# A change to a kernel

A Trainium2 kernel in Tile. Each change is traced through the code before it is run; then its result is given, and at the end why.

## The inputs

From the reference program:

~~~python
D_MODEL = 1024
BATCH = 1
SEQ = 512
DEPTH = 2
CHUNK = 64
Q_BLOCK = 128
N_A = DEPTH // 2
N_B = DEPTH - N_A
ALPHA = (2.0 * DEPTH) ** 0.25
BETA = (8.0 * DEPTH) ** -0.25
A_HEAD_DIM = 64
A_HEADS = D_MODEL // A_HEAD_DIM
LORA_W = 64
LORA_A = 64
LORA_G = 128
GN_EPS = 64e-5
B_HEAD_DIM = 64
B_HEADS = D_MODEL // (2 * B_HEAD_DIM)
SUBLN_EPS = 1e-5
REL_BUCKETS = 32
REL_MAX_DIST = 128
D_FF = 4 * D_MODEL
LN_EPS = 1e-5
kernel_name = "rwkv7_diffattn_yoco_deepnorm"
_drawn_inputs = setup_inputs
def setup_inputs(seed: int = 0) -> dict:
    key = jax.random.key(seed)
    ks = iter(jax.random.split(key, 40))
    d = D_MODEL
    f32 = jnp.float32
    def nrm(shape, s):
        return jax.random.normal(next(ks), shape, f32) * s
    x = jax.random.normal(next(ks), (BATCH, SEQ, d), f32)
    a_mu = jax.random.uniform(next(ks), (N_A, 6, d), f32)
    a_w_r = nrm((N_A, d, d), d ** -0.5)
    a_w_k = nrm((N_A, d, d), d ** -0.5)
    a_w_v = nrm((N_A, d, d), BETA * d ** -0.5)
    a_w_o = nrm((N_A, d, d), BETA * d ** -0.5)
    a_w0 = jax.random.uniform(next(ks), (N_A, d), f32, -6.0, 1.0)
    a_w1 = nrm((N_A, d, LORA_W), d ** -0.5)
    a_w2 = nrm((N_A, LORA_W, d), 0.5 * LORA_W ** -0.5)
    a_a0 = nrm((N_A, d), 0.1)
    a_a1 = nrm((N_A, d, LORA_A), d ** -0.5)
    a_a2 = nrm((N_A, LORA_A, d), 0.5 * LORA_A ** -0.5)
    a_g1 = nrm((N_A, d, LORA_G), d ** -0.5)
    a_g2 = nrm((N_A, LORA_G, d), LORA_G ** -0.5)
    a_k_k = 0.85 + nrm((N_A, d), 0.05)
    a_k_a = 1.0 + nrm((N_A, d), 0.05)
    a_r_k = nrm((N_A, A_HEADS, A_HEAD_DIM), 0.1)
    a_lnx_g = 1.0 + nrm((N_A, d), 0.05)
    a_lnx_b = nrm((N_A, d), 0.01)
    b_w_kv = jnp.concatenate([nrm((d, d), d ** -0.5), nrm((d, d), BETA * d ** -0.5)], axis=1)
    b_w_q = nrm((N_B, d, d), d ** -0.5)
    b_lam = nrm((N_B, 4, B_HEAD_DIM), 0.1)
    b_subln_g = 1.0 + nrm((N_B, 2 * B_HEAD_DIM), 0.05)
    b_w_o = nrm((N_B, d, d), BETA * d ** -0.5)
    rel_bias = nrm((REL_BUCKETS, B_HEADS), 0.5)
    mlp_w1 = nrm((DEPTH, d, D_FF), BETA * d ** -0.5)
    mlp_w2 = nrm((DEPTH, D_FF, d), BETA * D_FF ** -0.5)
    ln_g = 1.0 + nrm((DEPTH, 2, d), 0.05)
    ln_b = nrm((DEPTH, 2, d), 0.01)
    return {"x": x, "a_mu": a_mu, "a_w_r": a_w_r, "a_w_k": a_w_k, "a_w_v": a_w_v,
            "a_w_o": a_w_o, "a_w0": a_w0, "a_w1": a_w1, "a_w2": a_w2, "a_a0": a_a0,
            "a_a1": a_a1, "a_a2": a_a2, "a_g1": a_g1, "a_g2": a_g2, "a_k_k": a_k_k,
            "a_k_a": a_k_a, "a_r_k": a_r_k, "a_lnx_g": a_lnx_g, "a_lnx_b": a_lnx_b,
            "b_w_kv": b_w_kv, "b_w_q": b_w_q, "b_lam": b_lam, "b_subln_g": b_subln_g,
            "b_w_o": b_w_o, "rel_bias": rel_bias, "mlp_w1": mlp_w1, "mlp_w2": mlp_w2,
            "ln_g": ln_g, "ln_b": ln_b}
def setup_inputs(seed=0):
    import zlib
    import numpy as np
    out = dict(_drawn_inputs(seed))
    spreads = {}
    factors = {'a_w1': 8.0,
     'a_w2': 8.0,
     'a_a0': 6.934,
     'a_k_k': 20.461,
     'a_k_a': 5.46,
     'a_lnx_g': 5.964,
     'a_lnx_b': 34.443,
     'b_lam': 8.0,
     'b_subln_g': 4.683}
    for name, (base, spread) in spreads.items():
        noise = np.random.default_rng([zlib.crc32(name.encode()), seed]).standard_normal(out[name].shape)
        drawn = base * np.exp(spread * noise) if base else spread * noise
        out[name] = __import__('jax').numpy.asarray(drawn.astype(out[name].dtype))
    for name, factor in factors.items():
        out[name] = (out[name] * factor).astype(out[name].dtype)
    return out
~~~

## The kernel

This version passes the check below. Parts that the changes do not touch are left out, as marked.

~~~python
import math
from contextlib import ExitStack
import concourse.bass as bass
import concourse.tile as tile
from concourse import mybir
from concourse._compat import with_exitstack
F32 = mybir.dt.float32
F32R = mybir.dt.float32r
I32 = mybir.dt.int32
AF = mybir.ActivationFunctionType
ALU = mybir.AluOpType
AX = mybir.AxisListType
PSUM = bass.MemoryType.PSUM
DRAM = bass.MemoryType.DRAM
P = 128
D = 1024
T = 512
NT = T // P
NK = D // P
CH = 64
NCH = T // CH
HD = 64
NPAIR = 8
WCOL = 256
# ... lines 25 to 30 left out
SCALE = HD ** -0.5
# ... lines 32 to 35 left out
C_B2 = 384
C_SM = 386
C_J = 898
NCST = 898 + 128
V_MU, V_W0, V_A0, V_KK, V_KA, V_RK, V_LG, V_LB = 0, 6, 7, 8, 9, 10, 11, 12
NVEC = 13
class Trunk:
    def __init__(self, ctx, tc, a):
        self.ctx, self.tc, self.nc, self.a = ctx, tc, tc.nc, a
        self.n = 0
    def pool(self, name, bufs=1, side=None, space=None, ctx=None):
        kw = {}
        if side is not None:
            kw["side"] = side
        if space is not None:
            kw["space"] = space
        if space is None:
            kw["reuse_waits"] = "tile"
        return (ctx or self.ctx).enter_context(self.tc.tile_pool(name=name, bufs=bufs, **kw))
    def t(self, pool, tag, shape, dt=F32, bufs=None):
        self.n += 1
        kw = {} if bufs is None else {"bufs": bufs}
        return pool.tile(list(shape), dt, tag=tag, name=f"{tag}_{self.n}", **kw)
    def mul(self, eng, out, in0, in1):
        return eng.tensor_tensor(out=out, in0=in0, in1=in1, op=ALU.mult)
    def rsqrt(self, pool, tag, v, shape, bufs=4):
        nc = self.nc
        y = self.t(pool, tag, shape, bufs=bufs)
        w = self.t(pool, tag, shape, bufs=bufs)
        nc.vector.tensor_scalar(out=y.bitcast(I32), in0=v.bitcast(I32), scalar1=-0.5,
                                scalar2=1597463007.0, op0=ALU.mult, op1=ALU.add)
        for _ in range(3):
            nc.vector.tensor_tensor(out=w, in0=y, in1=y, op=ALU.mult)
            nc.vector.scalar_tensor_tensor(out=w, in0=w, scalar=-0.5, in1=v, op0=ALU.mult, op1=ALU.mult)
            nc.vector.scalar_tensor_tensor(out=y, in0=w, scalar=1.5, in1=y, op0=ALU.add, op1=ALU.mult)
        return y
    def split(self, hi, lo, src, lo_eng=None):
        self.nc.scalar.copy(out=hi, in_=src)
        (lo_eng or self.nc.vector).tensor_tensor(out=lo, in0=src, in1=hi, op=ALU.subtract)
    def weight(self, src, lo_eng=None):
        hi = self.t(self.wp, "whi", [P, NK, WCOL], F32R)
        lo = self.t(self.wp, "wlo", [P, NK, WCOL], F32R)
        h = NK // 2
        for i in range(2):
            s = self.t(self.ws, "wst", [P, h, WCOL])
            self.nc.sync.dma_start(out=s.rearrange("p k c -> p (k c)"), in_=src[:, i * h * WCOL:(i + 1) * h * WCOL])
            self.split(hi[:, i * h:(i + 1) * h], lo[:, i * h:(i + 1) * h], s, lo_eng)
        return hi, lo
    def mm3(self, ps, lhs, rhs, first, last):
        (lh, ll), (rh, rl) = lhs, rhs
        mm = self.nc.tensor.matmul
        mm(ps, lh, rh, start=first, stop=False)
        mm(ps, lh, rl, start=False, stop=False)
        mm(ps, ll, rh, start=False, stop=last)
    def dbg(self, name, ap):
        d = self.a.get("dbg", {})
        if name in d:
            self.nc.sync.dma_start(out=d[name], in_=ap)
    def setup(self):
        nc, a = self.nc, self.a
        cp = self.pool("const")
        self.cp = cp
        self.cst = self.t(cp, "cst", [P, NCST])
        self.cv = self.t(cp, "cv", [P, NVEC, NK])
        nc.sync.dma_start(out=self.cv, in_=a["cvec"])
        nc.sync.dma_start(out=self.cst, in_=a["cst"])
        self.ident = self.cst[:, C_ID:C_ID + P]
        self.dr = self.pool("dr", space=DRAM)
    def wunit(self, src, kh, lo_eng=None):
# ... lines 105 to 113 stand in the diff
        V, S, G, PE = nc.vector, nc.scalar, nc.gpsimd, nc.tensor
        cst, cv = self.cst, self.cv
        self.kD = self.t(self.dr, "kD", [NPAIR, P, T])
# ... lines 117 to 122 stand in the diff
        self.psA = self.ctx.enter_context(tc.tile_pool(name="psA", bufs=2, space=PSUM))
        psA = self.psA
        with ExitStack() as ph:
            psE = self.pool("psE", 2, space=PSUM, ctx=ph)
            psB = self.pool("psB", 4, space=PSUM, ctx=ph)
            lp = self.pool("lora", 1, ctx=ph)
            ip = self.pool("inv", 1, ctx=ph)
# ... lines 130 to 138 stand in the diff
            cka = self.t(lp, "cka", [P, NK])
            V.tensor_scalar(out=cka, in0=cv[:, V_KA, :], scalar1=-1.0, scalar2=1.0, op0=ALU.mult, op1=ALU.add)
            nka = self.t(lp, "nka", [P, NK])
            V.tensor_scalar_mul(nka, cv[:, V_KA, :], -1.0)
# ... lines 143 to 156 stand in the diff
                nc.sync.dma_start(out=xt[:, 2 * c:2 * c + 2, 1:T + 1], in_=a["xT"][:, 2 * c:2 * c + 2, :])
                nc.sync.dma_start(out=l1[:, 2 * c:2 * c + 2, :], in_=a["l1"][:, 2 * c:2 * c + 2, :])
# ... lines 159 to 183 stand in the diff
                    self.split(his[c], los[c], tmp)
                return his, los
            def proj_T(m, src):
                ps = [self.t(psA, "a", [P, T]) for _ in range(2)]
                for kh in range(2):
                    w = self.wunit(src, kh, G)
                    for h in range(2):
                        for k in range(4):
                            kk = 4 * kh + k
                            self.mm3(ps[h], tuple(z[:, k, h * P:(h + 1) * P] for z in w), (m[0][kk], m[1][kk]),
                                     kk == 0, kk == NK - 1)
                return ps
            mk = mix(2)
            pss = self.t(psB, "ch", [P, T])
# ... lines 198 to 218 stand in the diff
                ps = [self.t(psA, "a", [P, 2, WCOL]) for _ in range(2)]
                for kh in range(2):
                    w = self.wunit(a["wv"][g], kh, G)
                    for tt in range(NT):
                        for k in range(4):
                            kk = 4 * kh + k
# ... lines 225 to 239 stand in the diff
                g, q = p // 2, p % 2
                if q == 0:
                    start(g)
                gd = grp[g]
                gd[q] = el[p]
                self.amat(psE, q, gd)
                for half in range(2):
                    r0 = 64 * q + 32 * half
# ... lines 248 to 265 stand in the diff
            amat(1)
# ... lines 267 to 300 stand in the diff
        self.acc = [self.t(rp, f"acc{i}", [P, D]) for i in range(NT)]
        self.xh = [self.t(rp, f"xh{i}", [P, 4, T], F32R) for i in range(2)]
        self.xl = [self.t(rp, f"xl{i}", [P, 4, T], F32R) for i in range(2)]
        for i in range(NT):
            nc.sync.dma_start(out=self.acc[i], in_=a["x"][i * P:(i + 1) * P, :])
        with ExitStack() as ph:
            yp = self.pool("yT", 1, ctx=ph)
            yhi, ylo = [], []
            for p in range(NPAIR):
                yt = self.t(yp, "yt", [P, NT, P], bufs=3)
                nc.sync.dma_start(out=yt.rearrange("p a b -> p (a b)"), in_=self.yD[p])
                hi = self.t(yp, "yh", [P, NT, P], F32R, bufs=NPAIR)
                lo = self.t(yp, "yl", [P, NT, P], F32R, bufs=NPAIR)
                self.split(hi, lo, yt)
                yhi.append(hi)
                ylo.append(lo)
            self.outproj(a["wo"], yhi, ylo)
        self.ln(0)
    def amat(self, psA, q, gd):
        nc, cst = self.nc, self.cst
        PE = nc.tensor
        d = gd[q]
        ru, rv = slice(64 * q, 64 * q + 64), slice(64 - 64 * q, 128 - 64 * q)
        ra = gd["ra"][q]
        nat = gd["nat"][:, q]
        mask = cst[:, C_MASK:C_MASK + P].unsqueeze(1).to_broadcast([P, 4, P])
        for h in range(2):
            hs = slice(64 * h, 64 * h + 64)
            nc.sync.dma_start(out=ra[ru, h], in_=d["ar"][hs].rearrange("p c a t -> p c (a t)"))
            nc.sync.dma_start(out=gd["pc"][ru, h], in_=d["pc"][hs])
            for b in range(2):
                ps = self.t(psA, "e", [P, 4, P])
                cs = slice(4 * b, 4 * b + 4)
                for c in range(4):
                    PE.matmul(ps[:, c, :], d["bk"][hs, 4 * b + c].rearrange("p a t -> p (a t)"),
                              d["ar"][hs, 4 * b + c].rearrange("p a t -> p (a t)"), start=True, stop=True)
                nc.vector.tensor_tensor(out=gd["ab"][ru, h, cs, :], in0=ps[ru], in1=mask[ru], op=ALU.mult)
                nc.scalar.copy(out=ra[rv, h, cs, :], in_=ps[rv])
                self.mul(nc.gpsimd, ra[rv, h, cs, :], ra[rv, h, cs, :], mask[rv])
        for b in range(2):
            ps = self.t(psA, "e", [P, 4, P])
# ... lines 342 to 363 stand in the diff
        for s in range(31):
            n, m = 31 - s, s // 2 + 1
            tm = self.t(ip, "gtm", [P, 144], bufs=2)
            tmv = tm[:, 0:m * n].rearrange("p (i t) -> p i t", t=n)
            gv = GU[:, 0:m, s + 1:32]
            V.tensor_tensor(out=tmv, in0=GU[:, 0:m, s:s + 1].to_broadcast([P, m, n]),
                            in1=NU[:, s:s + 1, s + 1:32].to_broadcast([P, m, n]), op=ALU.mult)
# ... lines 371 to 397 stand in the diff
        cs = sg
        V.tensor_tensor_scan(cs, cst[:, C_SM:C_SM + T], sg, 0.0, ALU.mult, ALU.add)
# ... lines 400 to 409 stand in the diff
        V.scalar_tensor_tensor(out=rnb, in0=k32, scalar=nkk[:, p:p + 1], in1=rnb, op0=ALU.mult, op1=ALU.mult)
        ar = self.t(ep, "ar", [P, NCH, 2, CH], bufs=1)
        self.mul(G, ar[:, :, 0, :], c3(rnb), E1[:, :, 0:CH])
        bk = self.t(ep, "bk", [P, NCH, 2, CH], bufs=1)
        self.mul(G, rnb, rnb, av)
        V.tensor_tensor(out=bk[:, :, q, :], in0=c3(rnb), in1=c3(Ei), op=ALU.mult)
        V.tensor_scalar(out=av, in0=av, scalar1=nka[:, p:p + 1], scalar2=cka[:, p:p + 1], op0=ALU.mult, op1=ALU.add)
        V.tensor_tensor(out=k32, in0=k32, in1=av, op=ALU.mult)
# ... lines 418 to 513 stand in the diff
            for tt in range(NT):
                ps = self.t(self.psA, "a", [P, T])
                for k in range(NK):
                    self.mm3(ps[:, 0:WCOL], (yhi[k][:, tt, :], ylo[k][:, tt, :]), (w[0][:, k, :], w[1][:, k, :]),
                             k == 0, k == NK - 1)
                o = self.acc[tt][:, g * WCOL:(g + 1) * WCOL]
                self.nc.vector.scalar_tensor_tensor(out=o, in0=o, scalar=ALPHA, in1=ps[:, 0:WCOL], op0=ALU.mult, op1=ALU.add)
    def ln(self, i, final=False):
        nc, a = self.nc, self.a
        V, S, G, PE = nc.vector, nc.scalar, nc.gpsimd, nc.tensor
        with self.tc.tile_pool(name=f"ln{i}", bufs=1, reuse_waits="tile") as lp:
            gb = self.t(lp, "gb", [P, 2, D])
            nc.sync.dma_start(out=gb[:, 0, :], in_=a["lng"][i:i + 1, :].to_broadcast([P, D]))
            nc.sync.dma_start(out=gb[:, 1, :], in_=a["lnb"][i:i + 1, :].to_broadcast([P, D]))
            for tt in range(NT):
                x = self.acc[tt]
                st = self.t(lp, "st", [P, 2, 6], bufs=2)
                for j in range(2):
                    V.bn_stats(out=st[:, j, :], in_=x[:, j * T:(j + 1) * T])
                mv = self.t(lp, "mv", [P, 2], bufs=2)
                V.bn_aggr(out=mv, in_=st)
                v = self.t(lp, "ve", [P, 1], bufs=2)
                V.tensor_scalar_add(v, mv[:, 1:2], LN_EPS)
                r = self.rsqrt(lp, "lr", v, [P, 1])
                V.tensor_scalar(out=x, in0=x, scalar1=mv[:, 0:1], scalar2=r, op0=ALU.subtract, op1=ALU.mult)
                V.tensor_tensor(out=x, in0=x, in1=gb[:, 0, :], op=ALU.mult)
                V.tensor_tensor(out=x, in0=x, in1=gb[:, 1, :], op=ALU.add)
                if final:
                    nc.sync.dma_start(out=a["out"][tt * P:(tt + 1) * P, :], in_=x)
                    continue
                for j in range(2):
                    ps = self.t(self.psA, "a", [P, 4, P])
                    for c in range(4):
                        PE.transpose(ps[:, c, :], x[:, (4 * j + c) * P:(4 * j + c + 1) * P], self.ident)
                    self.split(self.xh[j][:, :, tt * P:(tt + 1) * P], self.xl[j][:, :, tt * P:(tt + 1) * P], ps)
    def xk(self, k):
        return self.xh[k // 4][:, k % 4, :], self.xl[k // 4][:, k % 4, :]
    def proj_T(self, w, c0, ps):
        for k in range(NK):
            self.mm3(ps, (w[0][:, k, c0:c0 + P], w[1][:, k, c0:c0 + P]), self.xk(k), k == 0, k == NK - 1)
    def mlp(self, l):
        nc, a = self.nc, self.a
        V, S, G = nc.vector, nc.scalar, nc.gpsimd
        with ExitStack() as ph:
            hp = self.pool("h", 1, ctx=ph)
            for grp in range(4):
                hs = []
                for j in range(4):
                    w = self.weight(a["m1"][l, 4 * grp + j])
                    for f in range(2):
                        ps = self.t(self.psA, "a", [P, T])
                        self.proj_T(w, f * P, ps)
                        r = self.t(hp, "r", [P, T], bufs=3)
                        S.activation(out=r, in_=ps, func=AF.Relu)
                        hh = self.t(hp, "hh", [P, T], F32R, bufs=16)
                        hl = self.t(hp, "hl", [P, T], F32R, bufs=16)
                        S.activation(out=hh, in_=r, func=AF.Square)
                        self.mul(G, r, r, r)
                        V.tensor_tensor(out=hl, in0=r, in1=hh, op=ALU.subtract)
                        hs.append((hh, hl))
                for n in range(4):
                    w = self.weight(a["m2"][l, grp, n])
                    for tt in range(NT):
                        ps = self.t(self.psA, "a", [P, T])
                        for k in range(NK):
                            self.mm3(ps[:, 0:WCOL], tuple(z[:, tt * P:(tt + 1) * P] for z in hs[k]),
                                     (w[0][:, k, :], w[1][:, k, :]), k == 0, k == NK - 1)
                        o = self.acc[tt][:, n * WCOL:(n + 1) * WCOL]
                        V.scalar_tensor_tensor(out=o, in0=o, scalar=ALPHA if grp == 0 else 1.0, in1=ps[:, 0:WCOL],
                                               op0=ALU.mult, op1=ALU.add)
    def attention(self):
        nc, a = self.nc, self.a
        V, S, G, PE = nc.vector, nc.scalar, nc.gpsimd, nc.tensor
        with ExitStack() as ph:
            ap = self.pool("att", 1, ctx=ph)
            psT = self.pool("psT", 2, space=PSUM, ctx=ph)
# ... lines 590 to 594 left out
            for c0, c1 in ((0, 512), (512, 640)):
                ps = self.t(self.psA, "a", [P, T])
                PE.matmul(ps[0:8, 0:c1 - c0], rb, oh[:, c0:c1], start=True, stop=True)
                V.tensor_copy(out=bv[:, c0:c1], in_=ps[0:8, 0:c1 - c0])
            bD = self.t(self.dr, "bD", [8, 640])
            nc.sync.dma_start(out=bD, in_=bv)
            lm = self.t(ap, "lm", [P, 4, HD])
            nc.sync.dma_start(out=lm.rearrange("p a d -> p (a d)"), in_=a["lam"].to_broadcast([P, 4 * HD]))
            lq = self.t(ap, "lq", [P, 2, HD])
            V.tensor_tensor(out=lq, in0=lm[:, 0::2, :], in1=lm[:, 1::2, :], op=ALU.mult)
            le = self.t(ap, "le", [P, 2])
            V.tensor_reduce(out=le, in_=lq, axis=AX.X, op=ALU.add)
            S.activation(out=le, in_=le, func=AF.Exp)
            nl = self.t(ap, "nl", [P, 1])
            V.scalar_tensor_tensor(out=nl, in0=le[:, 0:1], scalar=-1.0, in1=le[:, 1:2], op0=ALU.mult, op1=ALU.add)
# ... lines 610 to 617 left out
            for g in range(4):
# ... lines 619 to 638 left out
                for f in range(2):
# ... lines 640 to 642 left out
                    src = bD[h, 256:512]
# ... lines 644 to 650 left out
                    ss = self.t(ap, "ss", [P, NT], bufs=2)
                    for qb in range(NT):
# ... lines 653 to 673 left out
                        pt = self.t(psT, "t", [P, NT, P])
# ... lines 675 to 684 left out
                    rs = self.rsqrt(ap, "ar", ss, [P, NT])
                    orow = self.t(ap, "or", [P, NT, P], bufs=2)
                    pt = self.t(psT, "t", [P, NT, P])
# ... lines 688 to 691 left out
                    hi = self.t(ap, "yh", [P, NT, P], F32R, bufs=NPAIR)
                    lo = self.t(ap, "yl", [P, NT, P], F32R, bufs=NPAIR)
# ... lines 694 to 708 left out
def layout(inp):
    import numpy as np
    f = {k: np.asarray(v) for k, v in inp.items()}
    def cols(w):
# ... lines 713 to 724 left out
    l1 = np.concatenate([f["a_w1"][0], f["a_a1"][0], f["a_g1"][0]], axis=1)
# ... lines 726 to 740 left out
    cst = np.zeros((P, NCST), np.float32)
# ... lines 742 to 774 left out
~~~

## The check

Each version is built for the chip and then run in the instruction-level simulator with its race detector on. The run must end, and the outputs must be finite and agree with the reference within bounds. A version can fail by a data race, a semaphore race, a deadlock, NaN or inf, wrong values, a read of memory that it has not written, or a refusal by the build. The simulator fills memory that was never written with NaN and refuses most reads of bytes that still belong to an earlier tile. Tile gives a tile its slot at its first write; tiles of one tag take their slots in the order in which the code first writes them, while other ready work may be reordered; a deadlock over slots is found when the kernel is built. The race detector takes semaphore waits and drains, with what follows from them, as order. Queue order serves between TensorE's matmuls and transposes, except in the row-tile case below; on another engine it does not order a compute instruction's write after an earlier compute instruction's read, whatever the distance. It also counts as data races, when nothing orders them, two engines on one PSUM bank and 32-partition quadrant, reads included; two matmuls from different row tiles of one tiling mode into one bank and quadrant; and two Pool instructions in which different Q7 cores both read or both write the same 16 partitions, the cores being counted from each operand's start partition. A wait on an engine's compute instruction covers its earlier compute instructions. Most reads of SBUF or PSUM bytes last written under another tensor's name are refused, padding included.

## Change 1, to the kernel above

~~~diff
--- before.py
+++ after.py
@@ -105,9 +105,11 @@
         h = NK // 2
         hi = self.t(self.wp, "whi", [P, h, WCOL], F32R)
         lo = self.t(self.wp, "wlo", [P, h, WCOL], F32R)
-        s = self.t(self.ws, "wst", [P, h, WCOL])
-        self.nc.sync.dma_start(out=s.rearrange("p k c -> p (k c)"), in_=src[:, kh * h * WCOL:(kh + 1) * h * WCOL])
-        self.split(hi, lo, s, lo_eng)
+        for i in range(0, h, 2):
+            s = self.t(self.ws, "wst", [P, 2, WCOL])
+            k0 = kh * h + i
+            self.nc.sync.dma_start(out=s.rearrange("p k c -> p (k c)"), in_=src[:, k0 * WCOL:(k0 + 2) * WCOL])
+            self.split(hi[:, i:i + 2], lo[:, i:i + 2], s, lo_eng)
         return hi, lo
     def rwkv(self):
         nc, a, tc = self.nc, self.a, self.tc
@@ -117,6 +119,7 @@
         self.rD = self.t(self.dr, "rD", [NPAIR, P, T])
         self.vD = self.t(self.dr, "vD", [T, D])
         self.rnD = self.t(self.dr, "rnD", [16, T])
+        self.ssD = self.t(self.dr, "ssD", [16, T])
         nbD = self.t(self.dr, "nbD", [4, 2, 2, 16, 32, 32])
         gbD = self.t(self.dr, "gbD", [4, 2, 2, 16, 32, 32])
         self.yD = self.t(self.dr, "yD", [NPAIR, P, T])
@@ -130,9 +133,9 @@
             ep = self.pool("ew", 1, ctx=ph)
             ar_ = self.pool("arena", 12, ctx=ph)
             wx = ph.enter_context(ExitStack())
-            self.ws = self.pool("ws1", 2, side="right", ctx=wx)
-            self.wp = self.pool("wp1", 2, side="right", ctx=wx)
-            xc = wx.enter_context(ExitStack())
+            self.ws = self.pool("ws1", 3, ctx=wx)
+            self.wp = self.pool("wp1", 2, ctx=wx)
+            xc = ph.enter_context(ExitStack())
             xp = self.pool("xp", 1, side="right", ctx=xc)
             cvh = self.t(lp, "cvh", [P, 2, NK])
             S.activation(out=cvh, in_=cv[:, V_W0:V_A0 + 1, :], func=AF.Copy, scale=0.5)
@@ -143,14 +146,15 @@
             nkk = self.t(lp, "nkk", [P, NK])
             V.tensor_scalar_mul(nkk, cv[:, V_KK, :], -1.0)
             self.hg = self.t(lp, "hg", [P, T])
-            self.hw = self.t(lp, "hw", [64, T])
-            self.ha = self.t(lp, "ha", [64, T])
+            self.hwa = self.t(lp, "hwa", [P, T])
             self.cc = (cvh, cka, nka, nkk)
             cvm = self.t(lp, "cvm", [P, 6, NK])
             V.tensor_scalar(out=cvm, in0=cv[:, V_MU:V_MU + 6, :], scalar1=-1.0, scalar2=1.0, op0=ALU.mult, op1=ALU.add)
             def big(shape, dt=F32):
                 return self.t(ar_, "big", shape, dt)
             l1 = big([P, NK, 256])
+            lts = [big([P, 4, T]) for _ in range(2)]
+            lts = [t[:, j] for t in lts for j in range(4)]
             xt = self.t(xp, "xt", [P, NK, T + 1])
             V.memset(xt[:, :, 0:1], 0.0)
             for c in range(4):
@@ -159,25 +163,27 @@
             pw = self.t(psB, "ch", [P, T])
             pa = self.t(psB, "ch", [P, T])
             pg = self.t(psB, "ch", [P, T])
+            n = 0
             for c in range(NK):
                 x0 = xt[:, c, 1:T + 1]
-                xx = self.t(xp, "tmp", [P, T], bufs=4)
+                xx = lts[c % 2]
                 G.tensor_tensor(out=xx, in0=xt[:, c, 0:T], in1=x0, op=ALU.subtract)
-                for i, ps, c0, m in ((1, pw, 0, 64), (4, pa, 64, 64), (5, pg, 128, 128)):
-                    mx = self.t(xp, "tmp", [P, T], bufs=4)
+                for i, ps, c0, r in ((1, pw, 0, slice(0, 64)), (4, pa, 64, slice(64, P)), (5, pg, 128, slice(0, P))):
+                    mx = lts[2 + n % 6]
+                    n += 1
                     V.scalar_tensor_tensor(out=mx, in0=xx, scalar=cv[:, V_MU + i, c:c + 1], in1=x0,
                                            op0=ALU.mult, op1=ALU.add)
-                    PE.matmul(ps[0:m, :], l1[:, c, c0:c0 + m], mx, start=(c == 0), stop=(c == NK - 1))
+                    PE.matmul(ps[r, :], l1[:, c, c0:c0 + r.stop - r.start], mx, start=(c == 0), stop=(c == NK - 1))
+            S.activation(out=self.hwa[0:64], in_=pw[0:64, :], func=AF.Tanh)
             S.activation(out=self.hg, in_=pg, func=AF.Sigmoid)
-            S.activation(out=self.hw, in_=pw[0:64, :], func=AF.Tanh)
-            S.copy(out=self.ha, in_=pa[0:64, :])
+            S.copy(out=self.hwa[64:P], in_=pa[64:P, :])
             def mix(i):
                 his = [big([P, 4, T], F32R) for _ in range(2)]
                 los = [big([P, 4, T], F32R) for _ in range(2)]
                 his = [his[c // 4][:, c % 4, :] for c in range(NK)]
                 los = [los[c // 4][:, c % 4, :] for c in range(NK)]
                 for c in range(NK):
-                    tmp = self.t(xp, "tmp", [P, T], bufs=4)
+                    tmp = self.t(xp, "tmp", [P, T], bufs=3)
                     S.activation(out=tmp, in_=xt[:, c, 1:T + 1], func=AF.Copy, scale=cvm[:, i, c:c + 1])
                     V.scalar_tensor_tensor(out=tmp, in0=xt[:, c, 0:T], scalar=cv[:, V_MU + i, c:c + 1], in1=tmp,
                                            op0=ALU.mult, op1=ALU.add)
@@ -198,21 +204,24 @@
             for g in range(4):
                 for h, ps in enumerate(proj_T(mk, a["wk"][g])):
                     p = 2 * g + h
-                    ev = self.t(ip, "ev", [P, T], bufs=2)
+                    ev = self.t(self.ws, "ev", [P, T], bufs=2)
                     V.tensor_copy(out=ev, in_=ps)
                     nc.sync.dma_start(out=self.kD[p], in_=ev)
-                    sq = self.t(xp, "tmp", [P, T], bufs=4)
+                    sq = self.t(ep, "rnb", [P, T])
                     S.activation(out=sq, in_=ps, func=AF.Square, scale=cv[:, V_KK, p:p + 1])
                     PE.matmul(pss[0:16, :], cst[:, C_SEL + 16 * p:C_SEL + 16 * p + 16], sq,
                               start=(p == 0), stop=(p == NPAIR - 1))
             mr = mix(0)
-            ss = self.t(ip, "nu", [16, T])
-            V.tensor_scalar_max(ss, pss[0:16, :], 1e-24)
-            rn = self.rsqrt(ip, "ev", ss, [16, T], 2)
-            nc.sync.dma_start(out=self.rnD, in_=rn)
+            ss = self.t(ep, "rnb", [P, T])
+            V.tensor_scalar_max(ss[0:16], pss[0:16, :], 1e-24)
+            s8 = self.t(lp, "s8", [P, CH])
+            nc.sync.dma_start(out=self.ssD, in_=ss[0:16])
+            nc.sync.dma_start(out=s8, in_=self.ssD.rearrange("h (c t) -> (h c) t", t=CH))
+            rn = self.rsqrt(lp, "rn", s8, [P, CH], 2)
+            nc.sync.dma_start(out=self.rnD.rearrange("h (c t) -> (h c) t", t=CH), in_=rn)
             def r_proj(g):
                 for h, ps in enumerate(proj_T(mr, a["wr"][g])):
-                    ev = self.t(ip, "ev", [P, T], bufs=2)
+                    ev = self.t(self.ws, "ev", [P, T], bufs=2)
                     S.copy(out=ev, in_=ps)
                     nc.sync.dma_start(out=self.rD[2 * g + h], in_=ev)
             def v_proj(g):
@@ -225,15 +234,15 @@
                             self.mm3(ps[tt // 2][:, tt % 2, :], (mv[0][kk][:, tt * P:(tt + 1) * P], mv[1][kk][:, tt * P:(tt + 1) * P]),
                                      (w[0][:, k, :], w[1][:, k, :]), kk == 0 and tt % 2 == 0, kk == NK - 1 and tt % 2 == 1)
                 for i in range(2):
-                    vr = self.t(ip, "ev", [P, 2, WCOL], bufs=2)
+                    vr = self.t(self.ws, "ev", [P, 2, WCOL], bufs=2)
                     S.copy(out=vr, in_=ps[i])
                     nc.sync.dma_start(out=self.vD[2 * i * P:(2 * i + 2) * P, g * WCOL:(g + 1) * WCOL].rearrange("(b p) c -> p b c", p=P),
                                       in_=vr)
             grp, el = {}, {}
             def start(g):
                 grp[g] = {"ab": big([P, 2, NCH, P]), "ra": [big([P, 2, NCH, P]) for _ in range(2)],
-                          "nat": big([P, 2, NCH, P]), "gt": self.t(lp, "gt", [P, 16, 32], bufs=3),
-                          "pc": self.t(lp, "gpc", [P, 2, NCH], bufs=3)}
+                          "nat": big([P, 2, NCH, P]), "pc": self.t(lp, "gpc", [P, 2, NCH], bufs=3),
+                          "bon": self.t(lp, "bon", [P, NCH, 2], bufs=4)}
             def elem(p):
                 el[p] = self.elementwise(ep, lp, p, psE)
             def amat(p):
@@ -248,18 +257,13 @@
                     nc.sync.dma_start(out=nbD[g, q, half].rearrange("u s t -> s u t"),
                                       in_=gd["ab"].rearrange("p h c t -> p (h c) t")[r0:r0 + 32, :, 32 * half:32 * half + 32])
             def inv(g):
-                gd = grp[g]
-                self.inverse(ip, nbD[g], gbD[g])
-                for q in range(2):
-                    for half in range(2):
-                        r0 = 64 * q + 32 * half
-                        nc.sync.dma_start(out=gd["gt"][r0:r0 + 32], in_=gbD[g, q, half].rearrange("u s t -> s u t"))
+                self.inverse(ip, psE, nbD[g], gbD[g], grp[g])
             r_proj(0)
             elem(0)
             r_proj(1)
             mv = mix(3)
             xc.close()
-            cm = self.pool("cm", 1, side="right", ctx=wx)
+            cm = self.pool("cm", 1, side="right", ctx=ph)
             amat(0)
             elem(1)
             v_proj(0)
@@ -267,34 +271,31 @@
             inv(0)
             r_proj(2)
             r_proj(3)
-            def step(g, c):
-                gd = grp[g]
-                for q in range(2):
-                    if c == 0:
-                        gd[q]["yr"] = self.t(cm, "yr", [P, NT, P], bufs=4)
-                        gd[q]["sv"] = self.vload(cm, 0, 2 * g + q, True)
-                    self.chunk(psB, cm, c, g, q, gd)
             def early(p):
                 elem(p)
                 amat(p)
-            def fin(g):
-                for q in range(2):
-                    self.finish(cm, lp, psE, 2 * g + q, grp[g][q])
             early(2)
             early(3)
             v_proj(1)
             inv(1)
             v_proj(2)
             v_proj(3)
-            plan = {4: [lambda: early(4)],
-                    5: [lambda: early(5)], 6: [lambda: inv(2)], 8: [lambda: fin(0), lambda: early(6)],
-                    9: [lambda: early(7)], 10: [lambda: inv(3)], 12: [lambda: fin(1)], 16: [lambda: fin(2)], 20: [lambda: fin(3)]}
-            for st in range(21):
+            wx.close()
+            cm2 = self.pool("cm2", 1, ctx=ph)
+            early(4)
+            early(5)
+            inv(2)
+            first = (0, 2, 4, 10)
+            plan = {8: [lambda: early(6), lambda: early(7), lambda: inv(3)]}
+            for st in range(first[3] + NCH + 1):
                 for f in plan.get(st, []):
                     f()
                 for g in range(4):
-                    if 0 <= st - 4 * g < NCH:
-                        step(g, st - 4 * g)
+                    c = st - first[g]
+                    if 0 <= c < NCH:
+                        self.chunk(psB, cm, c, g, grp[g])
+                    if c == NCH:
+                        self.finish(cm2, lp, psE, g, grp[g])
         rp = self.pool("res", 1)
         self.ws = self.pool("ws", 4, side="right")
         self.wp = self.pool("wp", 2, side="right")
@@ -342,22 +343,24 @@
             for c in range(4):
                 PE.matmul(ps[:, c, :], d["bk"][:, 4 * b + c].rearrange("p a t -> p (a t)"), d["dg"][:, 4 * b + c], start=True, stop=True)
             nc.scalar.copy(out=nat[:, 4 * b:4 * b + 4], in_=ps)
-        d["ra"], d["nat"] = ra, nat
-    def vload(self, sp, c, p, zero=False):
-        rv = slice(64 - 64 * (p % 2), 128 - 64 * (p % 2))
-        ru = slice(64 * (p % 2), 64 * (p % 2) + 64)
-        t = self.t(sp, "uv", [P, 2, 2, HD], bufs=9)
-        src = self.vD[c * CH:(c + 1) * CH, p * P:(p + 1) * P]
-        for i in range(2):
-            self.nc.sync.dma_start(out=t[rv, i].rearrange("p h d -> p (h d)"), in_=src)
-        if zero:
-            self.nc.vector.memset(t[ru, 0], 0.0)
-        return t
-    def inverse(self, ip, nbD, gbD):
+        S = slice(64 * q, 64 * q + 64)
+        nc.scalar.copy(out=gd["bon"][S], in_=d["bon"][S])
+    def vload(self, cm, c, g):
+        r = []
+        for q in range(2):
+            rv = slice(64 - 64 * q, 128 - 64 * q)
+            t = self.t(cm, "uv", [P, 2, HD], bufs=12)
+            self.nc.sync.dma_start(out=t[rv].rearrange("p h d -> p (h d)"),
+                                   in_=self.vD[c * CH:(c + 1) * CH, (2 * g + q) * P:(2 * g + q + 1) * P])
+            if c == 0:
+                self.nc.vector.memset(t[64 * q:64 * q + 64], 0.0)
+            r.append(t)
+        return r
+    def inverse(self, ip, psE, nbD, gbD, gd):
         nc = self.nc
-        V = nc.vector
+        V, S, G, PE = nc.vector, nc.scalar, nc.gpsimd, nc.tensor
         NU = self.t(ip, "nu", [P, 32, 32])
-        GU = self.t(ip, "gu", [P, 16, 32])
+        GU = self.t(ip, "gu", [P, 16, 32], bufs=3)
         nc.sync.dma_start(out=GU, in_=self.a["i32"])
         for r in range(2):
             nc.sync.dma_start(out=NU[64 * r:64 * r + 64], in_=nbD.rearrange("p f u s t -> (p f u) s t"))
@@ -371,27 +374,54 @@
             V.tensor_tensor(out=gv, in0=gv, in1=tmv, op=ALU.add)
         for r in range(2):
             nc.sync.dma_start(out=gbD.rearrange("p f u (j r) t -> r (p f u) j t", r=2)[r], in_=GU[64 * r:64 * r + 64])
+        gt = self.t(ip, "gu", [P, 16, 32], bufs=3)
+        gf = self.t(ip, "gf", [P, 16, CH], bufs=3)
+        gd["gf"] = gf
+        half = [(slice(64 * q + 32 * f, 64 * q + 32 * f + 32), q, f) for q in range(2) for f in range(2)]
+        for R, q, f in half:
+            src = gbD[q, f].rearrange("u s t -> s u t")
+            nc.sync.dma_start(out=gt[R], in_=src)
+            nc.sync.dma_start(out=gf[R, :, 32 * f:32 * f + 32], in_=src)
+            if f == 1:
+                G.memset(gf[R, :, 0:32], 0.0)
+        gn = self.t(ip, "gu", [P, 16, 32], bufs=3)
+        V.transpose(out=gn.rearrange("p u t -> p (u t)"), in_=gt.rearrange("p u t -> p (u t)"))
+        ab = gd["ab"].rearrange("p h c t -> p (h c) t")
+        ps = self.t(psE, "e", [P, 16, 32])
+        for u in range(16):
+            for q in range(2):
+                R1, R2 = half[2 * q][0], half[2 * q + 1][0]
+                PE.matmul(ps[R2, u, :], ab[R1, u, 32:64], gn[R1, u, :], start=True, stop=True)
+        zs = self.t(ip, "gu", [P, 16, 32], bufs=3)
+        S.copy(out=zs[half[1][0]], in_=ps[half[1][0]])
+        V.tensor_copy(out=zs[half[3][0]], in_=ps[half[3][0]])
+        ps = self.t(psE, "e", [P, 16, 32])
+        for u in range(16):
+            for q in range(2):
+                R1, R2 = half[2 * q][0], half[2 * q + 1][0]
+                PE.matmul(ps[R1, u, :], zs[R2, u, :], gt[R2, u, :], start=True, stop=True)
+        S.copy(out=gf[half[0][0], :, 32:64], in_=ps[half[0][0]])
+        V.tensor_copy(out=gf[half[2][0], :, 32:64], in_=ps[half[2][0]])
     def elementwise(self, ep, lp, p, psA):
         nc, cst, cv = self.nc, self.cst, self.cv
         V, S, G, PE = nc.vector, nc.scalar, nc.gpsimd, nc.tensor
         cols = slice(p * P, (p + 1) * P)
         q = p % 2
         cvh, cka, nka, nkk = self.cc
-        w2 = self.t(lp, "w2", [64, P], bufs=2)
-        nc.sync.dma_start(out=w2, in_=self.a["w2"][:, cols])
-        a2 = self.t(lp, "a2", [64, P], bufs=2)
-        nc.sync.dma_start(out=a2, in_=self.a["a2"][:, cols])
+        wa = self.t(lp, "wa", [P, P], bufs=2)
+        nc.sync.dma_start(out=wa[0:64], in_=self.a["w2"][:, cols])
+        nc.sync.dma_start(out=wa[64:P], in_=self.a["a2"][:, cols])
         def c3(t):
             return t.rearrange("p (c t) -> p c t", t=CH)
         k32 = self.t(ep, "k32", [P, T], bufs=2)
         nc.sync.dma_start(out=k32, in_=self.kD[p])
         r32 = self.t(ep, "r32", [P, T], bufs=2)
         nc.sync.dma_start(out=r32, in_=self.rD[p])
-        rnb = self.t(ep, "rnb", [P, T], bufs=2)
+        rnb = self.t(ep, "rnb", [P, T])
         for h in range(2):
             nc.sync.dma_start(out=rnb[64 * h:64 * h + 64], in_=self.rnD[2 * p + h:2 * p + h + 1, :].to_broadcast([64, T]))
         ps = self.t(psA, "e", [P, T])
-        PE.matmul(ps, w2, self.hw, start=True, stop=True)
+        PE.matmul(ps, wa[0:64], self.hwa[0:64], start=True, stop=True)
         sg = self.t(ep, "t1", [P, T])
         S.activation(out=sg, in_=ps, func=AF.Tanh, bias=cvh[:, 0, p:p + 1], scale=0.5)
         V.tensor_scalar(out=sg, in0=sg, scalar1=0.5, scalar2=0.5, op0=ALU.mult, op1=ALU.add)
@@ -400,10 +430,10 @@
         E1 = self.t(ep, "e1", [P, NCH, CH + 1])
         V.memset(E1[:, :, 0:1], 1.0)
         S.activation(out=E1[:, :, 1:CH + 1], in_=c3(cs), func=AF.Exp, scale=-CDEC)
-        Ei = self.t(ep, "ei", [P, T])
+        Ei = cs
         S.activation(out=Ei, in_=cs, func=AF.Exp, scale=CDEC)
         ps = self.t(psA, "e", [P, T])
-        PE.matmul(ps, a2, self.ha, start=True, stop=True)
+        PE.matmul(ps, wa[64:P], self.hwa[64:P], start=True, stop=True)
         av = self.t(ep, "av", [P, T])
         S.activation(out=av, in_=ps, func=AF.Tanh, bias=cvh[:, 1, p:p + 1], scale=0.5)
         V.tensor_scalar(out=av, in0=av, scalar1=-0.5, scalar2=-0.5, op0=ALU.mult, op1=ALU.add)
@@ -418,96 +448,112 @@
         V.tensor_tensor(out=bk[:, :, 1 - q, :], in0=c3(k32), in1=c3(Ei), op=ALU.mult)
         V.tensor_tensor(out=ar[:, :, 1, :], in0=c3(r32), in1=E1[:, :, 1:CH + 1], op=ALU.mult)
         V.scalar_tensor_tensor(out=r32, in0=r32, scalar=cv[:, V_RK, p:p + 1], in1=k32, op0=ALU.mult, op1=ALU.mult)
-        pb = self.t(psA, "e", [P, NT, 2])
-        for tt in range(NT):
-            PE.matmul(pb[:, tt, :], r32[:, tt * P:(tt + 1) * P], cst[:, C_B2:C_B2 + 2], start=True, stop=True)
-        bon = self.t(ep, "bon", [P, NT, 2], bufs=4)
-        V.tensor_copy(out=bon, in_=pb)
+        R = slice(64 * q, 64 * q + 64)
+        pb = self.t(psA, "e", [P, NCH, 2])
+        for c in range(NCH):
+            PE.matmul(pb[R, c, :], r32[:, c * CH:(c + 1) * CH], cst[:, C_B2:C_B2 + 2], start=True, stop=True)
+        bon = self.t(ep, "bon", [P, NCH, 2], bufs=2)
+        V.tensor_copy(out=bon[R], in_=pb[R])
         pc = self.t(ep, "pc", [P, NCH], bufs=4)
         V.tensor_copy(out=pc.unsqueeze(2), in_=E1[:, :, CH:CH + 1])
         dg = self.t(ep, "dg", [P, NCH, P])
         self.mul(G, dg, pc.unsqueeze(2).to_broadcast([P, NCH, P]),
                  self.ident.unsqueeze(1).to_broadcast([P, NCH, P]))
         return {"ar": ar, "bk": bk, "dg": dg, "pc": pc, "bon": bon}
-    def chunk(self, psB, cm, c, g, q, gd):
+    def chunk(self, psB, cm, c, g, gd):
         nc = self.nc
-        V, S, PE = nc.vector, nc.scalar, nc.tensor
-        ab, gt, pc = gd["ab"], gd["gt"], gd["pc"]
-        d = gd[q]
+        V, S, G, PE = nc.vector, nc.scalar, nc.gpsimd, nc.tensor
+        ab, gf, pc, ra, nat = gd["ab"], gd["gf"], gd["pc"], gd["ra"], gd["nat"]
+        if c == 0:
+            gd["yr"] = self.t(cm, "yr", [P, NCH, 2, HD], bufs=3)
+            gd["sv"] = self.vload(cm, 0, g)
+        sv = gd["sv"]
         last = c == NCH - 1
+        R = [slice(0, 64), slice(64, P)]
+        QH = [(q, h) for q in range(2) for h in range(2)]
+        HQ = [(q, h) for h in range(2) for q in range(2)]
+        if not last:
+            nxt = self.vload(cm, c + 1, g)
+            if c:
+                sp_ = self.t(cm, "sps", [P, 2, HD], bufs=4)
+                for q in range(2):
+                    self.mul(G, sp_[R[q]], sv[q][R[q]], pc[R[q], :, c:c + 1].to_broadcast([64, 2, HD]))
         ch = self.t(psB, "ch", [P, 4, 2, HD])
-        rs = self.t(cm, "rs", [P, 2, HD], bufs=6)
-        R = slice(64 * q, 64 * q + 64)
-        R1, R2 = slice(64 * q, 64 * q + 32), slice(64 * q + 32, 64 * q + 64)
-        sv = d["sv"]
-        cp = S.copy
-        for h in range(2):
-            PE.matmul(ch[R, 0, h, :], d["ra"][:, h, c, 0:CH], sv[:, 0, h, :], start=True, stop=True)
-        cp(out=rs[R], in_=ch[R, 0])
-        for h in range(2):
-            PE.matmul(ch[R1, 1, h, :], gt[R1, 8 * h + c, :], rs[R1, h, :], start=True, stop=True)
-        cp(out=sv[R1, 1], in_=ch[R1, 1])
-        for h in range(2):
-            PE.matmul(ch[R2, 0, h, :], ab[R1, h, c, 32:64], sv[R1, 1, h, :], start=True, stop=True)
-        V.tensor_tensor(out=rs[R2], in0=ch[R2, 0], in1=rs[R2], op=ALU.add)
-        for h in range(2):
-            PE.matmul(ch[R2, 1, h, :], gt[R2, 8 * h + c, :], rs[R2, h, :], start=True, stop=True)
-        cp(out=sv[R2, 1], in_=ch[R2, 1])
-        nxt = None
+        rs = self.t(cm, "rs", [P, 2, HD], bufs=4)
+        for q, h in QH:
+            PE.matmul(ch[R[q], 0, h, :], ra[q][:, h, c, 0:CH], sv[q][:, h, :], start=True, stop=True)
+        S.copy(out=rs, in_=ch[:, 0])
+        for q, h in QH:
+            PE.matmul(ch[R[q], 3, h, :], ra[q][:, h, c, CH:2 * CH], sv[q][:, h, :], start=True, stop=True)
+        y = gd["yr"][:, c]
+        S.copy(out=y, in_=ch[:, 3])
+        for q, h in HQ:
+            PE.matmul(ch[R[q], 1, h, :], gf[R[q], 8 * h + c, :], rs[R[q], h, :], start=True, stop=True)
+        S.copy(out=sv[0][R[0]], in_=ch[R[0], 1])
+        V.tensor_copy(out=sv[1][R[1]], in_=ch[R[1], 1])
         if not last:
-            nxt = self.vload(cm, c + 1, 2 * g + q)
-            for h in range(2):
-                PE.matmul(ch[R, 2, h, :], d["nat"][:, c, 64 * h:64 * h + 64], sv[:, 1, h, :], start=True, stop=True)
-            if c:
-                for h in range(2):
-                    V.scalar_tensor_tensor(out=nxt[R, 0, h, :], in0=sv[R, 0, h, :], scalar=pc[R, h, c:c + 1], in1=ch[R, 2, h, :],
-                                           op0=ALU.mult, op1=ALU.add)
-            else:
-                V.tensor_copy(out=nxt[R, 0], in_=ch[R, 2])
-        y = slice(64 * (c % 2), 64 * (c % 2) + 64)
-        py = ch[:, 3]
-        for h in range(2):
-            PE.matmul(py[y, h, :], d["ra"][:, h, c, CH:2 * CH], sv[:, 0, h, :], start=True, stop=False)
-            PE.matmul(py[y, h, :], ab[R, h, c, CH:2 * CH], sv[R, 1, h, :], start=False, stop=True)
-        S.copy(out=d["yr"][y, c // 2, :], in_=py[y].rearrange("p h d -> p (h d)"))
-        d["sv"] = nxt
-    def finish(self, yp, lp, psE, p, d):
-        nc, a = self.nc, self.a
-        yr, bon = d["yr"], d["bon"]
+            for q, h in QH:
+                PE.matmul(ch[R[q], 2, h, :], nat[:, q, c, 64 * h:64 * h + 64], sv[q][:, h, :], start=True, stop=True)
+            for q in range(2):
+                if c:
+                    V.tensor_tensor(out=nxt[q][R[q]], in0=ch[R[q], 2], in1=sp_[R[q]], op=ALU.add)
+                else:
+                    V.tensor_copy(out=nxt[q][R[q]], in_=ch[R[q], 2])
+            gd["sv"] = nxt
+        for q, h in HQ:
+            PE.matmul(ch[R[q], 3, h, :], ab[R[q], h, c, CH:2 * CH], sv[q][R[q], h, :], start=True, stop=True)
+        V.tensor_tensor(out=y, in0=ch[:, 3], in1=y, op=ALU.add)
+    def finish(self, cm, lp, psE, g, gd):
+        nc, a, cv = self.nc, self.a, self.cv
+        yr = gd["yr"].rearrange("p c h d -> p c (h d)")
         V, S, G, PE = nc.vector, nc.scalar, nc.gpsimd, nc.tensor
-        cols = slice(p * P, (p + 1) * P)
-        g2 = self.t(lp, "g2", [P, P], bufs=2)
-        nc.sync.dma_start(out=g2, in_=a["g2"][:, cols])
-        y3 = yr.rearrange("p t (h d) -> p (t h) d", d=HD)
-        vr = self.t(yp, "vr", [P, NT, P], bufs=1)
-        nc.sync.dma_start(out=vr, in_=self.vD[:, cols].rearrange("(t p) d -> p t d", p=P))
-        v3 = vr.rearrange("p t (h d) -> p (t h) d", d=HD)
-        b3 = bon.rearrange("p t h -> p (t h)").unsqueeze(2).to_broadcast([P, 8, HD])
+        vr = self.t(cm, "vr", [P, NCH, P], bufs=2)
+        for q in range(2):
+            cols = slice((2 * g + q) * P, (2 * g + q + 1) * P)
+            nc.sync.dma_start(out=vr[64 * q:64 * q + 64], in_=self.vD[:, cols].rearrange("(c t) d -> t c d", t=CH))
+        y3 = yr.rearrange("p c (h d) -> p (c h) d", d=HD)
+        v3 = vr.rearrange("p c (h d) -> p (c h) d", d=HD)
+        b3 = gd["bon"].rearrange("p c h -> p (c h)").unsqueeze(2).to_broadcast([P, 16, HD])
         self.mul(G, v3, v3, b3)
-        m = self.t(yp, "gm", [P, 8], bufs=2)
+        m = self.t(cm, "gm", [P, 16])
         V.tensor_reduce(out=m, in_=y3, axis=AX.X, op=ALU.add)
         V.tensor_scalar_mul(m, m, 1.0 / HD)
-        V.tensor_tensor(out=y3, in0=y3, in1=m.unsqueeze(2).to_broadcast([P, 8, HD]), op=ALU.subtract)
-        sq = self.t(yp, "gsq", [P, 8, HD], bufs=1)
-        S.activation(out=sq, in_=y3, func=AF.Square)
-        s2 = self.t(yp, "gs2", [P, 8], bufs=2)
-        V.tensor_reduce(out=s2, in_=sq, axis=AX.X, op=ALU.add)
+        V.tensor_tensor(out=y3, in0=y3, in1=m.unsqueeze(2).to_broadcast([P, 16, HD]), op=ALU.subtract)
+        s2 = self.t(cm, "gs2", [P, 16])
+        for b in range(2):
+            sq = self.t(psE, "e", [P, 8, HD])
+            S.activation(out=sq, in_=y3[:, 8 * b:8 * b + 8], func=AF.Square)
+            V.tensor_reduce(out=s2[:, 8 * b:8 * b + 8], in_=sq, axis=AX.X, op=ALU.add)
         V.tensor_scalar(out=s2, in0=s2, scalar1=1.0 / HD, scalar2=GN_EPS, op0=ALU.mult, op1=ALU.add)
-        rs = self.rsqrt(yp, "gr", s2, [P, 8])
-        V.tensor_tensor(out=y3, in0=y3, in1=rs.unsqueeze(2).to_broadcast([P, 8, HD]), op=ALU.mult)
-        pt = self.t(psE, "e", [P, NT, P])
-        for tt in range(NT):
-            PE.transpose(pt[:, tt, :], yr[:, tt, :], self.ident)
-        yt = self.t(yp, "gsq", [P, NT, P], bufs=1)
-        S.activation(out=yt, in_=pt, func=AF.Identity, scale=self.cv[:, V_LG, p:p + 1], bias=self.cv[:, V_LB, p:p + 1])
-        pv = self.t(psE, "e", [P, NT, P])
-        for tt in range(NT):
-            PE.transpose(pv[:, tt, :], vr[:, tt, :], self.ident)
-        V.tensor_tensor(out=yt, in0=yt, in1=pv, op=ALU.add)
-        pg = self.t(psE, "e", [P, NT, P])
-        PE.matmul(pg.rearrange("p a b -> p (a b)"), g2, self.hg, start=True, stop=True)
-        V.tensor_tensor(out=yt, in0=yt, in1=pg, op=ALU.mult)
-        nc.sync.dma_start(out=self.yD[p], in_=yt.rearrange("p a b -> p (a b)"))
+        rs = self.rsqrt(cm, "gr", s2, [P, 16], 2)
+        V.tensor_tensor(out=y3, in0=y3, in1=rs.unsqueeze(2).to_broadcast([P, 16, HD]), op=ALU.mult)
+        yt = yr.rearrange("p (q b c) n -> p q b (c n)", q=2, b=2).rearrange("p q b (c t) -> p q b c t", t=CH)
+        pts = []
+        for b in range(2):
+            pt = self.t(psE, "e", [P, 4, P])
+            for c in range(4):
+                PE.transpose(pt[:, c, :], yr[:, 4 * b + c, :], self.ident)
+            pts.append(pt)
+        for b in range(2):
+            for q in range(2):
+                p = 2 * g + q
+                S.activation(out=yt[:, q, b], in_=pts[b][:, :, 64 * q:64 * q + 64], func=AF.Identity,
+                             scale=cv[:, V_LG, p:p + 1], bias=cv[:, V_LB, p:p + 1])
+        for b in range(2):
+            pv = self.t(psE, "e", [P, 4, P])
+            for c in range(4):
+                PE.transpose(pv[:, c, :], vr[:, 4 * b + c, :], self.ident)
+            for q in range(2):
+                V.tensor_tensor(out=yt[:, q, b], in0=yt[:, q, b], in1=pv[:, :, 64 * q:64 * q + 64], op=ALU.add)
+        for q in range(2):
+            p = 2 * g + q
+            g2 = self.t(lp, "g2", [P, P])
+            nc.sync.dma_start(out=g2, in_=a["g2"][:, p * P:(p + 1) * P])
+            pg = self.t(psE, "e", [P, T])
+            PE.matmul(pg, g2, self.hg, start=True, stop=True)
+            yq = yt[:, q].rearrange("p b c t -> p (b c t)")
+            V.tensor_tensor(out=yq, in0=yq, in1=pg, op=ALU.mult)
+            nc.sync.dma_start(out=self.yD[p], in_=yq)
     def outproj(self, w4, yhi, ylo):
         for g in range(4):
             w = self.weight(w4[g])
~~~

### Trace

1. The diff, hunk by hunk.
   - `wunit`: the stage becomes two `wst` tiles of [P, 2, 256] in place of one.
   - `rwkv` DRAM: `ssD` is added.
   - Pools: `ws1` and `wp1` move left, and `xc` sits under `ph`.
   - LoRA front: `hw` and `ha` merge into `hwa`; temporaries come from two `big` tiles, `lts`.
   - `ev` moves to `self.ws`, `sq` and `ss` to `ep` tag `rnb`; the rsqrt runs on `s8` [P, 64].
   - `start`, `inv` and the plan: `gt` leaves, `bon` enters, `cm` goes right, `cm2` opens after `wx.close()`, chunks take a whole group.
   - `amat` copies `bon`; `vload` makes one `uv` tile per pair.
   - `inverse` builds a full 64x64 `gf`.
   - `elementwise`: `wa`, in-place `Ei`, per-chunk `bon`.
   - `chunk` and `finish` are rewritten.

2. `wunit`. With h=4, i=0 and 2. For kh=1, k0=4 and 6, so the columns are 1024..1535 and 1536..2047. `hi[:, i:i+2]` covers 0..3, so every slice of `whi` and `wlo` is written.

3. SBUF space, in bytes per partition.
   - const: 4104 padded to 4128, plus 416, is 4544.
   - `lora`: cvh 64, three [P,8] tiles 96, hg and hwa 4096, cvm 192, s8 256, rn 512, wa 1024, gpc 192, bon 256, g2 512: 7200.
   - `inv`: nu 4096, gu 6144, gtm 1152, gf 12288: 23680.
   - `ew`: k32 and r32 8192, rnb, t1 and av 6144, e1 2080, ar and bk 8192, bon and pc 256, dg 4096: 28960.
   - arena: 12 x 8192 = 98304. `ws1`: 6144 + 4096 = 10240. `wp1`: 16384.
   - The left side is 189312. `xp` is 16416 + 6144 = 22560, total 211872. The Trainium skill's SBUF page gives about 208 KiB usable, so about 1,000 bytes remain.
   - `cm` is 12288 + 6144 + 2048 + 2048 = 22528, total 211840. `cm2` needs about 8.5 KB where 26 KB was freed. PSUM is 2+2+4 = 8 banks.

4. Pool nesting. The left order is lora, inv, ew, arena, ws1, wp1. `wx.close()` pops the last two, after `v_proj(3)`, the last `wunit` and last `ev`. On the right, `xp` closes before `cm` opens, and `mix(3)`, the last user of `tmp` and `xt`, comes before it. Nothing is popped out of order.

5. Can the 12 arena slots deadlock? l1 plus lts take 3, `mix(2)` 4, `mix(0)` 4: 11. `mix(3)` takes the free one and three of l1/lts; `start(0)` takes four that `mk` leaves after the wk projection. Live then: mr, mv, group 0, which is 12. `start(1)` follows `r_proj(3)`, which frees mr; `start(2)` follows `v_proj(3)`, which frees mv; `start(3)` is at st=8, after group 0's chunk 7 at st=7. Every needed release precedes its taker in code.

6. LoRA front. n runs 0..23 and `2 + n % 6` gives 2..7 of the eight slices; xx alternates 0 and 1. Reuse is ordered by Tile's tracked accesses. `ps[64:P]` takes `l1[:, c, 64:128]`, the a columns. `hwa[64:P]` pairs with `wa[64:P]`, which the a2 DMA fills. Both row halves of `hwa` are written before `elem(0)`.

7. rsqrt detour. `ss[0:16]` goes to `ssD`; "h (c t) -> (h c) t" gives 128 rows of 64, matching `s8`; the result returns through the same view to `rnD` [16, 512]. Tag `rn` with two buffers holds y and w.

8. `Ei = cs`: E1 reads `cs` first, then the exp writes in place, and later lines read only `Ei`. `bk` and `ar` keep one buffer; `elem(1)` comes after `amat(0)`. `bon[R]` is written and `amat` copies exactly that half into `gd["bon"]`, so both halves are filled by q=0 and q=1.

9. `inverse`. gt[s,u,t] acts as lhsT, so u1 = gt11ᵀ r1 and u2 = gt22ᵀ(r2 + ab12ᵀ u1). The cross block must be gt11·ab12·gt22. `gn` is the 32x32 transpose gt11ᵀ; the first matmul gives ab12ᵀ·gt11ᵀ in R2; the second gives zsᵀ·gt22 = gt11·ab12·gt22 in R1. `gf` rows of half 0 get the DMA and the copy; those of half 1 get the memset and the DMA, so all 64 columns are written. `zs` and `ps` are read only on the quadrants written.

10. Do row tiles collide there? First group: rows 0 to quadrant 1, rows 64 to quadrant 3. Second: rows 32 to quadrant 0, rows 96 to quadrant 2. No quadrant receives two row tiles. Each matmul is alone in its group, so the bits cleared by start, as the Trainium skill's PSUM page describes, harm no sum. Tag `gu` has three slots for GU, gt, gn, zs; zs takes GU's slot, whose last readers, the gbD stores, come earlier.

11. `chunk`, c=0. `vload` fills rv with v and memsets the state rows, so all 128 rows of `sv` are valid. `ra` reads for planes 0 and 3 come before u overwrites the state rows; at c≥1 the Pool product into `sps` also reads the state earlier, and Tile tracks that write-after-read. `nat` then multiplies u and v, and `nxt` = ch + decayed state: the old recurrence. `y` copies plane 3 before the `ab` matmuls overwrite it, then adds. K=64 matmuls go rows 0 to partitions 0..63 and rows 64 to 64..127, so row tiles stay in separate quadrants. At c=7 no `nxt` is made and the last `y` is still formed.

12. Could `uv`, `yr` or `gf` run out? At st=4 groups 0, 1 and 2 are live: 4 current tiles plus 4 next plus group 2's 4 is 12, equal to the buffers, and releases precede the next step. `yr` has 3: group 3 begins at st=10, group 0's finish is at st=8. `gf` has 3: `inv(3)` at st=8 follows group 0's last chunk. The loop range 19 covers st=18, group 3's finish.

13. Pool halves: the `sps` products start at partitions 0 and 64, on their own bytes; Tile orders tile hand-over to V. The memsets at 32 and 96 also touch disjoint bytes. Disjoint bytes do not clear a pair under the check's Pool rule, which counts different Q7 cores that both read or both write the same 16 partitions; such pairs need an order.

14. `finish`. `yt` aliases `yr`: does a write precede a transpose? Both b transposes are issued before any activation on `yt`, and Tile orders the writes after those reads. Each pt is [hd, (q t)]; columns 64q..64q+63 give four chunks, and `yt[:, q, b]` is [P,4,64], flattened to T in chunk order. The two `pts` fill both `e` slots, but the next `e` tile, pv, comes only after the activations that free the first. `sq` in PSUM is fp32, written by ScalarE and reduced by VectorE. `vr` is loaded on both halves; `b3` [P,16,64] matches (c h).

15. Weighing. No step produced a fault. The riskiest access is the in-place `yt` over `yr`, closed by `pts.append(pt)` finishing before the activation loop. A slim margin is the about 1,000 bytes of SBUF, which rests on the approximate usable size. The forecast is that the version passes.

Verdict before the run: it passes the check (chance of passing: 80 in 100).

### Result

The version passed the check.

## Why change 1 passed

A near version deadlocked:

~~~text
DeadlockException: Deadlock detected!
Tile g2_672_3764 (needed by I-3765, InstDMACopy from kernel.py::550) is waiting for a slot of tag 'g2' of pool 'lora' (bufs=1); all of that tag's slots are held by g2_670_3758.
Tile vr_691_3901 (needed by I-3902, InstDMACopy from kernel.py::512) is waiting for a slot of tag 'vr' of pool 'cm' (bufs=1); all of that tag's slots are held by vr_659_3701.
Tile yr_523_2955 (needed by I-2977, InstTensorCopy from kernel.py::488) is waiting for a slot of tag 'yr' of pool 'cm' (bufs=2); all of that tag's slots are held by yr_479_2659, yr_496_2771.
[cut]
~~~

From that version to this one:

~~~diff
--- before.py
+++ after.py
@@ -282,4 +282,5 @@
             v_proj(3)
             wx.close()
+            cm2 = self.pool("cm2", 1, ctx=ph)
             early(4)
             early(5)
@@ -295,5 +296,5 @@
                         self.chunk(psB, cm, c, g, grp[g])
                     if c == NCH:
-                        self.finish(cm, lp, psE, g, grp[g])
+                        self.finish(cm2, lp, psE, g, grp[g])
         rp = self.pool("res", 1)
         self.ws = self.pool("ws", 4, side="right")
@@ -465,5 +466,5 @@
         ab, gf, pc, ra, nat = gd["ab"], gd["gf"], gd["pc"], gd["ra"], gd["nat"]
         if c == 0:
-            gd["yr"] = self.t(cm, "yr", [P, NCH, 2, HD], bufs=2)
+            gd["yr"] = self.t(cm, "yr", [P, NCH, 2, HD], bufs=3)
             gd["sv"] = self.vload(cm, 0, g)
         sv = gd["sv"]
@@ -507,5 +508,5 @@
         yr = gd["yr"].rearrange("p c h d -> p c (h d)")
         V, S, G, PE = nc.vector, nc.scalar, nc.gpsimd, nc.tensor
-        vr = self.t(cm, "vr", [P, NCH, P])
+        vr = self.t(cm, "vr", [P, NCH, P], bufs=2)
         for q in range(2):
             cols = slice((2 * g + q) * P, (2 * g + q + 1) * P)
~~~

The easiest break was the supply of `yr` tiles. With `first = (0, 2, 4, 10)`, groups 0, 1 and 2 each hold one from st=4, and `finish` of group 0 comes only at st=8. `bufs=3` covers that; group 3 first writes its tile at st=10, after that finish.

The near version had `bufs=2`. Its message says yr_523 waits while yr_479 and yr_496 hold both slots, which are likely groups 2, 0 and 1. The rest of the cycle is likely this. Group 2's `S.copy(out=y, in_=ch[:, 3])` cannot run, so the later matmuls into the same `ch` bank wait behind that ScalarE read, and no next state forms. Group 2's `ch` and `sps` tiles at st=5 then cannot be written. Group 0's tiles of those tags at st=6 come later in code order, so group 0 never reaches its last chunk or its finish, and yr_479 is never released.

The rule is from the check: tiles of one tag are first written in code order. The `vr` and `g2` waits look downstream, since both belong to finishes that cannot complete. `vr` going to `bufs=2` with `yr` left at 2 was not run. Finding the cycle at build means nothing reached a chip.

The trace in hindsight. The forecast was right. Step 12 decided it, with "`yr` has 3: group 3 begins at st=10, group 0's finish is at st=8", and its 12 `uv` tiles at st=4 recount. Step 5's 12 arena slots also recount. Step 3's sums recount to 189312, 211872 and 211840 bytes. Step 1's "`cm` goes right" is false: the removed line already has `side="right"`, and only its context moves from `wx` to `ph`. Step 15 named the in-place `yt` as riskiest, while the near run shows the `yr` count was the tight one. The pass settles the doubt left on the approximate SBUF limit, as the build found space.

To carry over. When a change staggers groups that each hold a tile until a late finish, count the groups live at the busiest step against that tag's `bufs`, and follow whether a stalled group's tiles of shared tags come before the ones the finishing group still needs.
